# A change to a kernel

A Trainium2 kernel in raw Bass. Each change is traced through the code before it is run; then its result is given, and at the end why.

## The inputs

From the reference program:

~~~python
D_MODEL = 1024
BATCH = 1
SEQ = 512
DEPTH = 1
GRID_W = 64
CTX_LEN = 256
N_MIXERS = 4
D_FF = 4 * D_MODEL
N_MOD = 6
EPS = 1e-6
CONV_W = 3
HG_HEAD_DIM = 128
HG_HEADS = D_MODEL // HG_HEAD_DIM
HG_CHUNK = 32
S5_GROUP = 16
S5_GROUPS = D_MODEL // S5_GROUP
S5_STATE = 64
S5_DT_MIN = 1e-3
S5_DT_MAX = 1e-1
NA_HEADS = 16
NA_HEAD_DIM = D_MODEL // NA_HEADS
NA_ROWS = 8
NA_COLS = 16
NA_STRIP = 2 * NA_COLS
DEPTH_2 = 2
N_ATTN_HEADS = 8
HEAD_DIM = D_MODEL // 16
ATTN_DIM = N_ATTN_HEADS * HEAD_DIM
Q_BLOCK = 128
FORGET_BIAS_MEAN = 3.0
POOL_WINDOWS = (2, 4, 8, 16)
N_POOL_GROUPS = len(POOL_WINDOWS)
POOL_GROUP_DIM = D_MODEL // 8
POOL_DIM = N_POOL_GROUPS * POOL_GROUP_DIM
EVEN_IN_DIM = 3 * ATTN_DIM + N_ATTN_HEADS + POOL_DIM
EVEN_MIX_DIM = ATTN_DIM + POOL_DIM
CONV_DIM = D_MODEL
CONV_WIDTH = 31
D_FF_2 = 2816
FFN_CONV_WIDTH = 3
N_EVEN = (DEPTH_2 + 1) // 2
N_ODD = DEPTH_2 // 2
_drawn_inputs = setup_inputs
def setup_inputs(seed=0):
    out = dict(first_inputs(seed))
    for name, value in second_inputs(seed + 1).items():
        if name != "x":
            out[name + "_2"] = value
    return out
def setup_inputs(seed=0):
    import zlib
    import numpy as np
    out = dict(_drawn_inputs(seed))
    spreads = {}
    factors = {'norm_gains': 3.136,
     'even_q_norm_g_2': 6.268,
     'even_k_norm_g_2': 4.957,
     'odd_dw_b_2': 3.386,
     'odd_ln_b_2': 6.951,
     'ffn_conv_b_2': 3.341,
     'odd_norm_g_2': 3.405,
     'odd_ln_g_2': 3.218}
    for name, (base, spread) in spreads.items():
        noise = np.random.default_rng([zlib.crc32(name.encode()), seed]).standard_normal(out[name].shape)
        drawn = base * np.exp(spread * noise) if base else spread * noise
        out[name] = jnp.asarray(drawn.astype(out[name].dtype))
    for name, factor in factors.items():
        out[name] = (out[name] * factor).astype(out[name].dtype)
    return out
~~~

## The kernel

This version passes the check below. Parts that the changes do not touch are left out, as marked.

~~~python
from contextlib import ExitStack
import concourse.bass as bass
from concourse import mybir
F32 = mybir.dt.float32
F32R = mybir.dt.float32r
ALU = mybir.AluOpType
ACT = mybir.ActivationFunctionType
AX = mybir.AxisListType
ds = bass.ds
P = 128
T = 512
TB = T // P
D = 1024
DC = D // P
F1 = 4 * D
F2 = 2816
NG = F2 // P
HEADS, DH = 8, 64
WINDOWS = (2, 4, 8, 16)
WINDOW_STEPS = sum(w.bit_length() - 1 + w - 1 for w in WINDOWS)
TAPS = 31
PADU = TAPS - 1
TAPS_PE = (0, 3, 4, 4, 4, 5, 9, 13)
TAPS_ADD = (10, 10, 10, 10, 10, 10, 9, 7)
TAPS_EARLY = 10
TAPS_DVE = tuple(TAPS - a - b for a, b in zip(TAPS_PE, TAPS_ADD))
RING = 6
POOL_SUMS = 4
EPS = 1e-6
UW = 256
MASKED = 1e30
LN_EXP, SILU, SIGMOID = "natural_log_exp_and_others", "silu_and_others", "sigmoid_and_others"
U_SCIN, U_SCOUT, U_MLP = 0, 12, 16
U_EVEN = U_MLP + 32
U_EOUT = U_EVEN + 8
U_PW1 = U_EOUT + 4 + 34
U_PW2 = U_PW1 + 8
U_FFN = (U_EOUT + 4, U_PW2 + 4)
U_END = U_FFN[1] + 34
GROUPS = ((0, 4, 8), (4, 4, 8), (8, 3, 6))
ROWS, TILE_ROWS = {}, []
# ... lines 42 to 52 left out
VT = len(TILE_ROWS)
TILE_COL = [sum(TILE_ROWS[:t]) for t in range(VT)]
S_EPS, S_BF, S_CS, S_MOD, S_DUMP = 0, 1, 2, 10, 58
S_MN, S_RS, S_RR = 112, 120, 128
S_GS0, S_MG0, S_GS1, S_MG1, S_Q8 = 66, 74, 82, 90, 98
ST_X0, ST_Y0, ST_X1, ST_Y1, ST_X2, ST_F0, ST_X3, ST_F1 = range(8)
def summed(a):
    return (a // 2 + 1, (a + 1) // 2) if a < 8 else (a - 3, 4)
def window_mods(u):
    first = 8 + u + (u + 2) // 3
    return range(first, first + (2 if u % 3 == 0 else 1))
def scaled_tap(n, k):
    return sum(TAPS_ADD[:n]) + k
def added_tap(n, k):
    return scaled_tap(n, k) - n - 1
def program(nc, i, out):
    ctx = ExitStack()
    with ctx:
        base = (nc.sbuf_base + 63) // 64 * 64
        def at(name, kib, shape, dt=F32):
            return nc.alloc_sbuf_tensor_at(name, shape, dt, offset=base + int(kib * 1024))
        def sem(name):
            return ctx.enter_context(nc.semaphore(name))
        X = at("X", 0, [P, DC, T])
        XH = at("XH", 16, [P, DC, T], F32R)
        XL = at("XL", 32, [P, DC, T], F32R)
        OT = at("OT", 16, [P, TB, T])
        PS = at("PS", 24, [P, 4, T])
        HH = at("HH", 48, [P, 8, T], F32R)
        HL = at("HL", 64, [P, 8, T], F32R)
        VROW = at("VROW", 48, [P, VT, P])
        CR = at("CR", 48, [97, HEADS, T])
        UP = at("UP", 64, [P, 4, 16 + T])
        PA = at("PA", 72.5, [P, 2, 16 + T])
        RAW = at("RAW", 80, [P, 2, 8, UW])
        WH = at("WH", 96, [P, 2, 8, UW], F32R)
        WL = at("WL", 112, [P, 2, 8, UW], F32R)
        Y = at("Y", 128, [P, DC, T])
        XROW = at("XROW", 128, [P, TB, D])
        QK = at("QK", 128, [P, 8, T])
        UPAD = at("UPAD", 128, [P, DC, PADU + T])
        VCOL = at("VCOL", 145, [P, sum(TILE_ROWS)])
        MACC = at("MACC", 148.5, [P, 6 * D])
        SQT = at("SQT", 148.5, [P, 8, T])
        V = at("V", 164.5, [P, TB, T])
        CV = at("CV", 148.5, [P, DC, T])
        ARAW = at("ARAW", 172.5, [P, 2, 8, UW])
        FRAW = at("FRAW", 172.5, [P, 8, P])
        FH = at("FH", 176.5, [P, 8, P], F32R)
        FL = at("FL", 180.5, [P, 8, P], F32R)
        DG = at("DG", 172.5, [P, 2, max(TAPS_PE), P])
        PIVOT = at("PIVOT", 186.5, [P, T])
        CP = at("CP", 48, [P, 8, T])
        PRD = at("PRD", 64, [P, RING, T])
        SQS = at("SQS", 76, [P, T])
        WP = at("WP", 184.5, [P, 4, P])
        QS = at("QS", 172.5, [97, 2, T])
        KS = at("KS", 176.5, [97, 2, T])
        PR = at("PR", 180.5, [P, 2, T])
        PT = at("PT", 188.5, [P, 2, T])
        TA = at("TA", 188.5, [P, 2, T])
        TF = at("TF", 192.5, [P, 2, T])
        CA = at("CA", 188.5, [8, 2, 256 + T])
        ZP = at("ZP", 196.5, [P, 2, 2 + T])
        R = at("R", 200.75, [P, T])
        SQ = at("SQ", 202.75, [P, T])
        IDENT = at("IDENT", 204.75, [P, P])
        ONES = at("ONES", 205.25, [P, P])
        BD = at("BD", 205.75, [P, P])
        MASK = at("MASK", 206.25, [P, P])
        small = at("small", 206.75, [P, 136])
        PS_ = ctx.enter_context(nc.psum_tensor("PSUM", [P, 8, T], F32))
        ST_BANK, COL_BANK = 4, 5
        S_BANKS = (2, 3, 6, 7)
        TURN_BANKS, LAST_BANKS = (6, 7, 4, 5), (2, 3, 6, 7)
        TAP_BANKS, SUM_BANK, SQUARE_BANK = ((4, 5), (6, 7)), 4, 5
        def col(name, k=0, n=1):
            t, r = ROWS[name]
            return VCOL[:, ds(k + (TILE_COL[t] + r), n)] if not isinstance(k, int) else \
                VCOL[:, TILE_COL[t] + r + k:TILE_COL[t] + r + k + n]
        def sc_(k, n=1):
            return small[:, k:k + n]
# ... lines 135 to 154 left out
        s_fw, s_fh, s_fl, s_f = sem("forget_w"), sem("forget_w_hi"), sem("forget_w_lo"), sem("forget_logits")
        e_f, e_a, e_c, e_cr = sem("logit_biased"), sem("logit_act"), sem("cumsum_step"), sem("decay_rows")
        e_q, e_sq, s_hn, e_ln, e_r = (sem("qk_" + x) for x in ("chunk", "squared", "head_sum", "ln", "rms"))
        e_u, e_w = sem("pool_input"), sem("window_step")
        s_wp, e_mx, s_pm, e_ph = sem("pool_w"), sem("pool_mixed"), sem("pool_product"), sem("pool_hi")
        a_qk, a_row = sem("head_qk"), sem("head_decay_rows")
        a_s, a_min, a_e, a_rr = (sem("attn_" + x) for x in ("scores", "min", "exp", "recip"))
        a_t, a_tc, a_o, a_oe = (sem("attn_" + x) for x in ("turned", "copied", "out", "out_copied"))
# ... lines 163 to 176 left out
        def wview(name, layer=0):
            return i[name][layer].rearrange("(k p) n -> p k n", p=P)
        @block.sync
        def _(sp):
            def load(u, j, w, c0, k0=0, kn=8):
                if not (isinstance(u, int) and u < 2):
                    sp.wait_ge(s_lo, u * 2 - 2)
                sp.dma_start(RAW[:, j, 0:kn, :], w[:, k0:k0 + kn, ds(c0, UW)]).then_inc(s_raw[j], 16)
            def load_mod(a):
                if a in (3, 5, 7, 9):
                    sp.wait_ge(s_ap, summed(a - 2)[1])
                elif a >= 2:
                    sp.wait_ge(s_ad, summed(a - 2)[0])
                sp.dma_start(ARAW[:, a % 2], ada[:, :, a * UW:a * UW + UW]).then_inc(s_ar[a % 2], 16)
            ada = wview("ada_w")
            x_rows = i["x"][0].rearrange("(b p) d -> p b d", p=P)
            def rows(name, ap, n):
                t, r = ROWS[name]
                sp.dma_start(VROW[r:r + n, t, :], ap).then_inc(s_vin if t else s_vin0, 16)
            def r128(ap):
                return ap.rearrange("(r p) -> r p", p=P)
# ... lines 198 to 255 left out
                    load(it * 2 + (U_EVEN + j), j, ein, it * (2 * UW) + j * UW)
            for j in range(2):
                load(U_EVEN + 6 + j, j, ein, 1544 + j * UW)
            eout = wview("even_w_out_2")
            load(U_EOUT, 0, eout, 0)
            load(U_EOUT + 1, 1, eout, UW)
            sp.wait_ge(e_c, 11)
            sp.dma_start(CR[64:65, :, :], CA[:, 1, 256:256 + T]).then_inc(e_cr, 16)
            sp.dma_start(CR[96:97, :, :], CA[:, 1, 256:256 + T]).then_inc(e_cr, 16)
            load(U_EOUT + 2, 0, eout, 2 * UW)
            load(U_EOUT + 3, 1, eout, 3 * UW)
            def feed_forward(layer):
                up, down = wview("ffn_w_up_2", layer), wview("ffn_w_down_2", layer)
                u = U_FFN[layer]
                for first, steps, kn in GROUPS:
                    with sp.Fori(0, steps) as it:
                        load(it * 2 + u, 0, up, it * UW + first * UW)
                        load(it * 2 + (u + 1), 1, up, it * UW + (F2 + first * UW))
                    u += 2 * steps
                    with sp.Fori(0, 2) as it:
                        for j in range(2):
                            load(it * 2 + (u + j), j, down, it * (2 * UW) + j * UW, 2 * first, kn)
                    u += 4
            feed_forward(0)
            pw1, pw2 = wview("odd_w_pw1_2"), wview("odd_w_pw2_2")
            pw1 = pw1.rearrange("p k (h n) -> p k h n", h=2)
            for n in range(DC):
                sp.wait_ge(s_lo, (U_PW1 + n) * 2 - 2)
                sp.dma_start(RAW[:, n % 2, :, 0:P], pw1[:, :, 0, n * P:n * P + P]).then_inc(s_raw[n % 2], 16)
                sp.dma_start(RAW[:, n % 2, :, P:UW], pw1[:, :, 1, n * P:n * P + P]).then_inc(s_gate[n % 2], 16)
            with sp.Fori(0, 2) as it:
                for j in range(2):
                    load(it * 2 + (U_PW2 + j), j, pw2, it * (2 * UW) + j * UW)
            feed_forward(1)
            rows_out = out[0].rearrange("(b p) d -> p b d", p=P)
            for n in range(3):
                sp.wait_ge(s_yc, 2 * n + 4)
                sp.dma_start(rows_out[:, :, n * UW:n * UW + UW], XROW[:, :, n * UW:n * UW + UW]).then_inc(s_out, 16)
            for b in range(TB):
                sp.wait_ge(s_ya, b + 1)
                sp.dma_start(out[0, b * P:b * P + P, 3 * UW:D], XROW[:, b, 3 * UW:D]).then_inc(s_out, 16)
            sp.wait_ge(s_out, 16 * (3 + TB))
        @block.gpsimd
        def _(pool):
            for m, v in ((IDENT, 0.0), (ONES, 1.0), (BD, 0.0), (MASK, 0.0)):
                pool.memset(m[:, :], v).then_inc(s_const0, 1)
            pool.memset(sc_(S_EPS), EPS).then_inc(s_const, 1)
            pool.wait_ge(s_const0, 4)
            pool.affine_select(out=IDENT[:, :], in_=IDENT[:, :], compare_op=ALU.not_equal, fill=1.0, base=0,
                               pattern=[[-1, P]], channel_multiplier=1).then_inc(s_const, 1)
            pool.affine_select(out=MASK[:, :], in_=MASK[:, :], compare_op=ALU.is_ge, fill=MASKED, base=0,
                               pattern=[[-1, P]], channel_multiplier=1).then_inc(s_const, 1)
            for h in range(2):
                pool.wait_ge(s_const, 3 + h)
                pool.memset(BD[h * DH:h * DH + DH, h * DH:h * DH + DH], 1.0).then_inc(s_const, 1)
            pool.wait_ge(s_const, 5)
            pool.memset(ZP[:, :, 0:1], 0.0).then_inc(s_const, 1)
            pool.wait_ge(s_const, 6)
            pool.memset(ZP[:, :, T + 1:T + 2], 0.0).then_inc(s_const, 1)
            pool.wait_ge(s_mm, U_MLP + 32)
            pool.memset(UP[:, :, 0:16], 0.0).then_inc(s_zero, 1)
            pool.wait_ge(e_u, 4)
            pool.wait_ge(s_mm, U_EVEN + 8)
            step = 0
            for g, w in enumerate(WINDOWS):
                src, have = UP[:, g, :], 1
                while have < w:
                    last = 2 * have == w
                    lo = 16 if last else 2 * have - 1
                    dst = PS[:, g, :] if last else PA[:, step % 2, lo:]
                    if step:
                        pool.wait_ge(e_w, step)
                    pool.tensor_tensor(dst, src[:, lo:], src[:, lo - have:16 + T - have], ALU.add).then_inc(e_w, 1)
                    src, have, step = PA[:, step % 2, :], 2 * have, step + 1
            for g, w in enumerate(WINDOWS):
                for t in range(w - 1):
                    pool.wait_ge(e_w, step)
                    pool.tensor_scalar(PS[:, g, t:t + 1], PS[:, g, t:t + 1], float(w) / (t + 1), 0.0,
                                       ALU.mult, ALU.add).then_inc(e_w, 1)
                    step += 1
            pool.wait_ge(a_s, 8 * (HEADS // 2))
            pool.memset(MASK[:, :], -1.0 / P).then_inc(g_k, 1)
            def add_scaled(n):
                for k in range(1, TAPS_ADD[n]):
                    before = added_tap(n, k)
                    pool.wait_ge(g_p, scaled_tap(n, k) + 1)
                    if before:
                        pool.wait_ge(g_a, before)
                    pool.tensor_tensor(CP[:, n, :], CP[:, n, :], PRD[:, before % RING, :], ALU.add).then_inc(g_a, 1)
            def add_sums(n):
                pool.wait_ge(g_x, n + 1)
                pool.wait_ge(n_p, n - 1)
                pool.tensor_tensor(SQ[:, :], SQ[:, :], CV[:, n, :], ALU.add).then_inc(n_p, 1)
                pool.wait_ge(n_q, n + 1)
                pool.wait_ge(n_b, n - 1)
                pool.tensor_tensor(SQS[:, :], SQS[:, :], TA[:, n % 2, :], ALU.add).then_inc(n_b, 1)
            for n in range(4):
                add_scaled(n)
            pool.wait_ge(g_x, 2)
            pool.wait_ge(g_c, 1)
            pool.tensor_tensor(CP[:, 0, :], CV[:, 0, :], PIVOT[:, :], ALU.add).then_inc(g_z, 1)
            pool.tensor_tensor(CV[:, 1, :], CV[:, 1, :], PIVOT[:, :], ALU.add).then_inc(g_z, 1)
            add_scaled(4)
            pool.wait_ge(g_z, 2)
            pool.tensor_tensor(SQ[:, :], CP[:, 0, :], CV[:, 1, :], ALU.add).then_inc(n_p, 1)
            pool.wait_ge(n_q, 2)
            pool.tensor_tensor(SQS[:, :], TA[:, 0, :], TA[:, 1, :], ALU.add).then_inc(n_b, 1)
            add_scaled(5)
            add_sums(2)
            add_sums(3)
            add_scaled(6)
            add_sums(4)
            add_scaled(7)
        @block.scalar
        def _(act):
            def hi_half(u, j, half, kn=8):
                if half == 0:
                    if not (isinstance(u, int) and u < 2):
                        act.wait_ge(s_mm, u - 1)
                    act.wait_ge(s_raw[j], (u - j) * 8 + 16)
                    if isinstance(u, int) and U_PW1 <= u < U_PW2:
                        act.wait_ge(s_gate[j], (u - U_PW1 - j) * 8 + 16)
                a, b = (0, 4) if half == 0 else (4, kn)
                act.activation(WH[:, j, a:b, :], RAW[:, j, a:b, :], ACT.Copy).then_inc(s_hi, 1)
            def prep_late(u):
                hi_half(u, 1, 0)
                hi_half(u, 1, 1)
            def square(stat, m, src):
                q = 8 * stat + m
                act.wait_ge(s_xu, q + 1)
                if m_at_least(m, 2):
                    act.wait_ge(s_sqa, m + (9 * stat))
                act.activation(TF[:, m % 2 if isinstance(m, int) else 0, :], src, ACT.Square).then_inc(s_sqr, 1)
            def m_at_least(m, n):
                return not isinstance(m, int) or m >= n
            def rms(stat, scale):
                act.wait_ge(s_ss, stat + 1)
                act.activation(R[:, :], PS_[:, ST_BANK, :], ACT.Ln, bias=sc_(S_EPS), scale=scale).then_inc(s_ln, 1)
                act.wait_ge(s_ln, stat + 1)
                act.activation(R[:, :], R[:, :], ACT.Exp, scale=-0.5).then_inc(s_r, 1)
            def split_shift(m, gs, sh):
                for c in range(DC):
                    act.wait_ge(sp_t, 8 * m + c + 1)
                    act.activation(TF[:, c % 2, :], TA[:, c % 2, :], ACT.Identity, scale=sc_(gs + c),
                                   bias=sc_(sh + c)).then_inc(sp_y, 1)
                    act.wait_ge(sp_y, 8 * m + c + 1)
                    act.activation(XH[:, c, :], TF[:, c % 2, :], ACT.Copy).then_inc(sp_h, 1)
            def split(m, gain, k):
                for c in range(DC):
                    act.wait_ge(sp_t, 8 * m + c + 1)
                    act.activation(XH[:, c, :], TA[:, c % 2, :], ACT.Copy, scale=col(gain, k + c)).then_inc(sp_h, 1)
            act.wait_ge(s_ve, 1)
            act.activation(sc_(S_CS, 8), col("c", 0, 8), ACT.Silu).then_inc(s_cs, 1)
            act.preload_act_table_set(LN_EXP)
            for c in range(DC):
                square(ST_X0, c, X[:, c, :])
            act.wait_ge(s_const, 1)
            rms(ST_X0, 1.0 / D)
            for u in range(2):
                hi_half(u, u, 0)
                hi_half(u, u, 1)
# ... lines 417 to 446 left out
            for g in range(4):
                with act.Fori(0, 2) as it:
                    for j in range(2):
                        u = it * 2 + (U_MLP + 8 * g + j)
                        hi_half(u + 2, j, 0)
                        for c in range(2):
                            act.wait_ge(m_r, it * 4 + (8 * g + 2 * j + c + 1))
                            act.activation(TF[:, c, :], TA[:, c, :], ACT.Square).then_inc(m_f, 1)
                        hi_half(u + 2, j, 1)
                        for c in range(2):
                            act.wait_ge(m_f, it * 4 + (8 * g + 2 * j + c + 1))
                            act.activation(HH[:, ds(it * 4 + (2 * j + c), 1), :], TF[:, c:c + 1, :], ACT.Copy
                                           ).then_inc(m_h, 1)
                if g < 3:
                    with act.Fori(0, 2) as it:
                        for j in range(2):
                            u = it * 2 + (U_MLP + 8 * g + 4 + j)
                            hi_half(u + 2, j, 0)
                            hi_half(u + 2, j, 1)
            for u in range(U_MLP + 28, U_MLP + 32):
                if u < U_MLP + 31:
                    hi_half(u + 2, u % 2, 0)
                    hi_half(u + 2, u % 2, 1)
                for c in range(2):
                    n = 2 * (u - U_MLP - 28) + c
                    square(ST_Y1, n, Y[:, n, :])
            rms(ST_Y1, 1.0 / D)
            for c in range(DC):
                square(ST_X2, c, X[:, c, :])
            rms(ST_X2, 1.0 / D)
            act.wait_ge(s_fw, 16)
            act.activation(FH[:, :, :], FRAW[:, :, :], ACT.Copy).then_inc(s_fh, 1)
            split(2, "even_norm", 0)
            prep_late(U_EVEN + 1)
            act.wait_ge(e_f, 1)
            act.activation(CA[:, 0, 0:T], CA[:, 1, 0:T], ACT.Abs).then_inc(e_a, 1)
            act.wait_ge(e_a, 1)
            act.activation(CA[:, 0, 0:T], CA[:, 0, 0:T], ACT.Exp, scale=-1.0).then_inc(e_a, 1)
            act.wait_ge(e_a, 2)
            act.activation(CA[:, 0, 0:T], CA[:, 0, 0:T], ACT.Ln, bias=ONES[0:8, 0:1]).then_inc(e_a, 1)
            for u in range(U_EVEN, U_EVEN + 8):
                hi_half(u + 2, u % 2, 0)
                hi_half(u + 2, u % 2, 1)
                if u < U_EVEN + 4:
                    for c in range(2):
                        n = 2 * (u - U_EVEN) + c
                        act.wait_ge(e_q, n + 1)
                        act.activation(SQT[:, n, :], QK[:, n, :], ACT.Square).then_inc(e_sq, 1)
                else:
                    n0 = 2 * (u - U_EVEN - 4)
                    if n0 == 6:
                        act.wait_ge(e_cr, 32)
                    for n in (n0, n0 + 1):
                        act.wait_ge(s_hn, n + 1)
                        act.activation(SQT[:, n, :], PS_[:, 6 + n % 2, :], ACT.Ln, bias=sc_(S_EPS), scale=1.0 / DH
                                       ).then_inc(e_ln, 1)
                    for n in (n0, n0 + 1):
                        act.wait_ge(e_ln, n + 1)
                        act.activation(SQT[:, n, :], SQT[:, n, :], ACT.Exp, scale=-0.5).then_inc(e_r, 1)
            def decay_rows(n):
                act.wait_ge(e_cr, 32)
                act.wait_ge(a_qk, 2 * n + 2)
                act.activation(QS[64:65, n % 2, :], CR[64:65, n, :], ACT.Copy).then_inc(a_row, 1)
                act.activation(KS[96:97, n % 2, :], CR[96:97, n, :], ACT.Copy).then_inc(a_row, 1)
            decay_rows(0)
            decay_rows(1)
            for s in range(4 * HEADS + 2):
                if s < 4 * HEADS:
                    n = (s % 4 + 1) * P
                    act.wait_ge(a_min, s + 1)
                    if s >= 2:
                        act.wait_ge(a_t, s - 1)
                    act.activation(PR[:, s % 2, 0:n], PS_[:, S_BANKS[s % 4], 0:n], ACT.Exp, scale=-1.0,
                                   bias=sc_(S_MN + s % 8), accum_out=sc_(S_RS + s % 8)).then_inc(a_e, 1)
                if s >= 2:
                    k, n = s - 2, ((s - 2) % 4 + 1) * P
                    act.wait_ge(a_t, k + 1)
                    if k >= 2:
                        act.wait_ge(a_o, k - 1)
                    act.activation(PT[:, k % 2, 0:n], PS_[:, 4 + k % 2, 0:n], ACT.Copy).then_inc(a_tc, 1)
                if s % 4 == 1 and 5 <= s < 4 * HEADS - 4:
                    decay_rows(s // 4 + 1)
            for c in range(4):
                act.wait_ge(a_ot, 16)
                act.activation(XH[:, c, :], PS_[:, c, :], ACT.Copy).then_inc(a_h, 1)
            for g in range(4):
                act.wait_ge(s_pm, g + 1)
                act.activation(XH[:, 4 + g, :], PS_[:, 4 + g, :], ACT.Copy, scale=col("pool_scale", g)).then_inc(e_ph, 1)
            for u in range(U_EOUT, U_EOUT + 4):
                if u < U_EOUT + 3:
                    hi_half(u + 2, u % 2, 0)
                    hi_half(u + 2, u % 2, 1)
                for c in range(2):
                    n = 2 * (u - U_EOUT) + c
                    square(ST_F0, n, X[:, n, :])
            rms(ST_F0, 1.0 / D)
            def turned_copy(nth, n):
                b = nth % 2 * 2
                act.wait_ge(s_yt, nth + 1)
                act.activation(XROW[:, b:b + 2, n * UW:n * UW + UW],
                               PS_[:, TURN_BANKS[nth % 4], :].rearrange("p (b n) -> p b n", b=2), ACT.Copy
                               ).then_inc(s_yc, 1)
            def feed_forward(layer, next_stat):
                u = U_FFN[layer]
                t0 = 4 * 11 * layer
                act.preload_act_table_set(SILU)
                for first, steps, kn in GROUPS:
                    with act.Fori(0, steps) as it:
                        for j, half in ((0, 0), (1, NG)):
                            hi_half(it * 2 + (u + 2 + j), j, 0)
                            for c in range(2):
                                z = it * 4 + (t0 + 4 * first + 2 * j + c + 1)
                                act.wait_ge(f_z, z)
                                if j == 1:
                                    act.wait_ge(f_s, it * 2 + (t0 // 2 + 2 * first + c + 1))
                                act.activation(TA[:, c, :], ZP[:, c, 2:T + 2], ACT.Identity,
                                               scale=col(f"fw{layer}2", it * 2 + (half + 2 * first + c)),
                                               bias=col(f"fb{layer}", it * 2 + (half + 2 * first + c))).then_inc(f_t, 1)
                            hi_half(it * 2 + (u + 2 + j), j, 1)
                            for c in range(2):
                                if j == 0:
                                    act.wait_ge(f_y, it * 8 + (2 * t0 + 8 * first + 3 + c))
                                    act.activation(TF[:, c, :], TA[:, c, :], ACT.Silu).then_inc(f_s, 1)
                                else:
                                    act.wait_ge(f_p, it * 2 + (t0 // 2 + 2 * first + c + 1))
                                    act.activation(HH[:, ds(it * 2 + c, 1), :], TF[:, c:c + 1, :], ACT.Copy).then_inc(f_h, 1)
                    u += 2 * steps
                    last = first + steps == 11
                    if not last:
                        with act.Fori(0, 2) as it:
                            for j in range(2):
                                hi_half(it * 2 + (u + 2 + j), j, 0)
                                hi_half(it * 2 + (u + 2 + j), j, 1)
                    else:
                        if next_stat is not None:
                            act.preload_act_table_set(LN_EXP)
                        else:
                            for half in range(2):
                                turned_copy(half, 3)
                        for v in range(u, u + 4):
                            if v + 2 < U_END and not (next_stat is not None and v == u + 3):
                                hi_half(v + 2, v % 2, 0)
                                hi_half(v + 2, v % 2, 1)
                            if next_stat is not None:
                                for c in range(2):
                                    n = 2 * (v - u) + c
                                    square(next_stat, n, X[:, n, :])
                    u += 4
            split(3, "ffn_norm", 0)
            prep_late(U_FFN[0] + 1)
            feed_forward(0, ST_X3)
            rms(ST_X3, 1.0 / D)
            split(4, "odd_norm", 0)
            prep_late(U_PW1 + 1)
            def square_chunk(n):
                if n < 2:
                    act.wait_ge(g_z, n + 1)
                else:
                    act.wait_ge(g_x, n + 1)
                    if n <= POOL_SUMS + 2:
                        act.wait_ge(n_b, max(1, n - 2))
                    else:
                        act.wait_ge(n_s, n - POOL_SUMS - 2)
                act.activation(TA[:, n % 2, :], CV[:, n, :] if n else CP[:, 0, :], ACT.Square).then_inc(n_q, 1)
            act.preload_act_table_set(SIGMOID)
            for n in range(DC):
# ... lines 613 to 630 left out
                for k in range(TAPS_ADD[n]):
                    if n == DC - 1 and k == 5:
                        square_chunk(6)
                    tap, before = TAPS_DVE[n] + k, added_tap(n, k)
                    if k and before >= RING:
                        act.wait_ge(g_a, before - RING + 1)
                    act.activation(PRD[:, before % RING, :] if k else CP[:, n, :], UPAD[:, n, tap:tap + T], ACT.Copy,
# ... lines 638 to 679 left out
        def _(dve):
            tt, stt = dve.tensor_tensor, dve.scalar_tensor_tensor
            def lo_half(u, j, half, kn=8):
                dve.wait_ge(s_hi, u * 2 + (half + 1))
                a, b = (0, 4) if half == 0 else (4, kn)
                tt(WL[:, j, a:b, :], RAW[:, j, a:b, :], WH[:, j, a:b, :].bitcast(F32), ALU.subtract).then_inc(s_lo, 1)
            def prep_late(u):
                lo_half(u, 1, 0)
                lo_half(u, 1, 1)
            def clear_sum(stat):
                dve.memset(SQ[:, :], 0.0).then_inc(s_sqa, 1)
            def add_square(stat, m):
                dve.wait_ge(s_sqr, 8 * stat + m + 1)
                dve.wait_ge(s_sqa, 9 * stat + 1 + m)
                tt(SQ[:, :], SQ[:, :], TF[:, m % 2, :], ALU.add).then_inc(s_sqa, 1)
            def banks(j, c):
                return PS_[:, 2 * j + c, :]
            def mod_unit(a):
                dve.wait_ge(s_ar[a % 2], 16 * (a // 2 + 1))
                dst = MACC[:, a * UW:a * UW + UW]
                for k in range(8):
                    w, s = ARAW[:, a % 2, k, :], sc_(S_CS + k)
                    if k == 0:
                        dve.tensor_scalar(dst, w, s, None, ALU.mult).then_inc(s_as, 1)
                        continue
                    dve.wait_ge(s_as, 7 * (summed(a)[0] - 1) + k)
                    stt(dst, w, s, dst, ALU.mult, ALU.add).then_inc(s_as if k < 7 else s_ad, 1)
            def split(m, gs=None, gain=None, k=0):
                dve.wait_ge(s_r, (ST_X0, ST_X1, ST_X2, ST_F0, ST_X3, ST_F1)[m] + 1)
                def scaled(c):
                    tt(TA[:, c % 2, :], X[:, c, :], R[:, :], ALU.mult).then_inc(sp_t, 1)
                scaled(0)
                scaled(1)
                for c in range(DC):
# ... lines 714 to 716 left out
                    else:
                        stt(XL[:, c, :], TA[:, c % 2, :], col(gain, k + c), XH[:, c, :].bitcast(F32), ALU.mult,
                            ALU.subtract).then_inc(s_x, 1)
                    if c + 2 < DC:
# ... lines 721 to 723 left out
            def post_norm(stat, nth, gate):
                dve.wait_ge(s_r, stat + 1)
                clear_sum(stat + 1)
                tt(TA[:, 0, :], Y[:, 0, :], R[:, :], ALU.mult).then_inc(s_pn, 1)
                for c in range(DC):
                    if c + 1 < DC:
                        if c >= 1:
                            dve.wait_ge(s_xu, 8 * (stat + 1) + c)
                        tt(TA[:, (c + 1) % 2, :], Y[:, c + 1, :], R[:, :], ALU.mult).then_inc(s_pn, 1)
                    dve.wait_ge(s_pn, 8 * nth + c + 1)
                    stt(X[:, c, :], TA[:, c % 2, :], sc_(gate + c), X[:, c, :], ALU.mult, ALU.add).then_inc(s_xu, 1)
                    if c >= 1:
                        add_square(stat + 1, c - 1)
                add_square(stat + 1, DC - 1)
            def residual_window(u, j, n, stat=None, dst=X, first=False, prep=True):
                dve.wait_ge(s_mm, u + 1)
                for c in range(2):
                    d = dst[:, ds(n + c, 1), :] if not isinstance(n, int) else dst[:, n + c:n + c + 1, :]
                    src = PS_[:, 2 * j + c:2 * j + c + 1, :]
                    ins = dve.tensor_copy(d, src) if first else tt(d, src, d, ALU.add)
                    if stat is not None:
                        ins.then_inc(s_xu, 1)
                    elif c == 1:
                        ins.then_inc(s_ev, 1)
                if stat is not None:
                    dve.wait_ge(s_xu, 8 * stat + n + 2)
                    dve.tensor_copy(sc_(S_DUMP), sc_(S_EPS)).then_inc(s_ev, 1)
                if prep and not (stat is not None and n == 6):
                    lo_half(u + 2, j, 0)
                    lo_half(u + 2, j, 1)
# ... lines 754 to 778 left out
            dve.wait_ge(s_ac, 1)
            tt(sc_(S_MOD, 16), PS_[:, COL_BANK, 0:16], col("ada_b", 0, 16), ALU.add).then_inc(s_sm, 1)
            dve.wait_ge(s_sm, 1)
            dve.wait_ge(s_ve, VT)
            stt(sc_(S_GS0, 8), sc_(S_MOD + 8, 8), 1.0, col("gains", 0, 8), ALU.add, ALU.mult).then_inc(s_sm, 1)
            dve.tensor_scalar(sc_(S_Q8), col("q_g"), -DH ** -0.5, None, ALU.mult).then_inc(s_sm, 1)
            split(0)
            for u in range(12):
# ... lines 787 to 791 left out
                elif u % 3 == 1:
                    dve.wait_ge(s_ev, u)
                    for c in range(2):
                        tt(ZP[:, c, 1:T + 1], banks(j, c), TF[:, c, :], ALU.mult).then_inc(c_z, 1)
                    dve.wait_ge(c_z, 2 * step + 2)
                    dve.tensor_copy(sc_(S_DUMP), sc_(S_EPS)).then_inc(s_ev, 1)
                    for tap, off in ((0, 0), (2, 2)):
                        for c in range(2):
# ... lines 800 to 804 left out
                            stt(TA[:, c, :], ZP[:, c, off:off + T], col("sc_conv", 8 * tap + n), TA[:, c, :],
                                ALU.mult, ALU.add).then_inc(c_y, 1)
                else:
                    for c in range(2):
                        dve.wait_ge(c_y, 4 * step + 3 + c)
                        tt(TA[:, c, :], banks(j, c), TA[:, c, :], ALU.mult).then_inc(c_g, 1)
                    dve.wait_ge(c_g, 2 * step + 2)
                    dve.tensor_copy(sc_(S_DUMP), sc_(S_EPS)).then_inc(s_ev, 1)
# ... lines 813 to 822 left out
            for u in range(12, 16):
                residual_window(u, u % 2, 2 * (u - 12), ST_Y0, Y, first=True)
                if u == 14:
                    dve.wait_ge(s_ac, 2)
                    tt(sc_(S_MOD + 16, 32), PS_[:, COL_BANK, 16:48], col("ada_b", 16, 32), ALU.add).then_inc(s_sm, 1)
                    dve.wait_ge(s_sm, 4)
                    tt(sc_(S_MG0, 8), sc_(S_MOD + 16, 8), col("gains", 8, 8), ALU.mult).then_inc(s_sm, 1)
                    stt(sc_(S_GS1, 8), sc_(S_MOD + 32, 8), 1.0, col("gains", 16, 8), ALU.add, ALU.mult).then_inc(s_sm, 1)
                    tt(sc_(S_MG1, 8), sc_(S_MOD + 40, 8), col("gains", 24, 8), ALU.mult).then_inc(s_sm, 1)
                    dve.wait_ge(s_sm, 7)
            post_norm(ST_Y0, 0, S_MG0)
# ... lines 834 to 864 left out
            dve.wait_ge(s_f, 1)
            dve.tensor_scalar(CA[:, 1, 0:T], PS_[0:8, COL_BANK, :], small[0:8, S_BF:S_BF + 1], None, ALU.add
                              ).then_inc(e_f, 1)
            dve.wait_ge(e_a, 3)
# ... lines 869 to 872 left out
            for n in range(9):
                dve.wait_ge(e_c, n + 2)
                a, b = n % 2, (n + 1) % 2
                tt(CA[:, b, 256:256 + T], CA[:, a, 256:256 + T], CA[:, a, 256 - 2 ** n:256 + T - 2 ** n], ALU.add
                   ).then_inc(e_c, 1)
            for u in range(U_EVEN, U_EVEN + 8):
# ... lines 879 to 898 left out
                if k == 6:
                    dve.wait_ge(s_f, 1)
                    dve.memset(QS[64:97, :, :], 0.0).then_inc(s_zero, 1)
                    dve.memset(KS[64:97, :, :], 0.0).then_inc(s_zero, 1)
                    dve.wait_ge(s_zero, 3)
                    dve.memset(QS[96:97, :, :], 1.0)
                    dve.memset(KS[64:65, :, :], -1.0).then_inc(s_zero, 1)
            dve.wait_ge(e_r, 8)
            def scaled_head(n):
                lo, hi, pair = n % 2 * DH, n % 2 * DH + DH, n // 2
                if n >= 2:
                    dve.wait_ge(a_s, 4 * n - 4)
                stt(QS[0:DH, n % 2, :], QK[lo:hi, pair, :], small[lo:hi, S_Q8:S_Q8 + 1], SQT[lo:hi, pair, :],
                    ALU.mult, ALU.mult).then_inc(a_qk, 1)
                stt(KS[0:DH, n % 2, :], QK[lo:hi, pair + 4, :], col("k_g")[lo:hi, :], SQT[lo:hi, pair + 4, :],
                    ALU.mult, ALU.mult).then_inc(a_qk, 1)
            scaled_head(0)
            scaled_head(1)
            for s in range(4 * HEADS + 4):
                if s < 4 * HEADS:
                    n = (s % 4 + 1) * P
                    dve.wait_ge(a_s, s + 1)
                    dve.tensor_reduce(sc_(S_MN + s % 8), PS_[:, S_BANKS[s % 4], 0:n], AX.X, ALU.min).then_inc(a_min, 1)
                if 2 <= s < 4 * HEADS + 2:
                    dve.wait_ge(a_e, s - 1)
                    dve.reciprocal(sc_(S_RR + (s - 2) % 8), sc_(S_RS + (s - 2) % 8)).then_inc(a_rr, 1)
                if s >= 4:
# ... lines 926 to 928 left out
                    dve.tensor_scalar(OT[:, k % 4, k // 4 * DH:k // 4 * DH + DH], PS_[:, k % 2, 0:DH],
                                      sc_(S_RR + k % 8), None, ALU.mult).then_inc(a_oe, 1)
                if s % 4 == 0 and 4 <= s < 4 * HEADS - 4:
                    scaled_head(s // 4 + 1)
            for c in range(4):
                dve.wait_ge(a_h, c + 1)
                tt(XL[:, c, :], PS_[:, c, :], XH[:, c, :].bitcast(F32), ALU.subtract).then_inc(s_x, 1)
            dve.wait_ge(e_w, WINDOW_STEPS)
            for g, w in enumerate(WINDOWS):
                stt(UP[:, g, 16:], PS[:, g, :], 1.0 / w, UP[:, g, 16:], ALU.mult, ALU.subtract).then_inc(e_mx, 1)
            for g in range(4):
                dve.wait_ge(e_ph, g + 1)
                stt(XL[:, 4 + g, :], PS_[:, 4 + g, :], col("pool_scale", g), XH[:, 4 + g, :].bitcast(F32),
                    ALU.mult, ALU.subtract).then_inc(s_x, 1)
            clear_sum(ST_F0)
            for u in range(U_EOUT, U_EOUT + 4):
                residual_window(u, u % 2, 2 * (u - U_EOUT), ST_F0)
            def feed_forward(layer, next_stat):
# ... lines 947 to 949 left out
                for first, steps, kn in GROUPS:
                    with dve.Fori(0, steps) as it:
                        for j, half in ((0, 0), (1, NG)):
# ... lines 953 to 961 left out
                            for tap in (1, 0):
                                for c in range(2):
# ... lines 964 to 968 left out
                                    stt(TA[:, c, :], ZP[:, c, tap:tap + T],
                                        col(f"fw{layer}{tap}", it * 2 + (half + 2 * first + c)), TA[:, c, :],
                                        ALU.mult, ALU.add).then_inc(f_y, 1)
                            if j == 1:
                                for c in range(2):
                                    dve.wait_ge(f_y, y + 3 + c)
                                    dve.wait_ge(f_s, it * 2 + (t0 // 2 + 2 * first + c + 1))
                                    tt(TF[:, c, :], TF[:, c, :], TA[:, c, :], ALU.mult).then_inc(f_p, 1)
                            lo_half(it * 2 + (u + 2 + j), j, 1)
                            if j == 1:
# ... lines 979 to 1000 left out
            def pw1_window(n):
                j = n % 2
                dve.wait_ge(s_mm, U_PW1 + n + 1)
                dve.wait_ge(g_s, n + 1)
                tt(UPAD[:, n, PADU:], PS_[:, 2 * j, :], TF[:, j, :], ALU.mult).then_inc(g_u, 1)
                dve.wait_ge(g_u, n + 1)
                dve.tensor_copy(sc_(S_DUMP), sc_(S_EPS)).then_inc(s_ev, 1)
                lo_half(U_PW1 + n + 2, j, 0)
                lo_half(U_PW1 + n + 2, j, 1)
            def taps(n):
                done, single = sum(TAPS_DVE[:n]), n == DC - 1
                a, b = (PS_[:, bank, :] for bank in TAP_BANKS[n % 2])
                for tap in range(TAPS_DVE[n]):
                    if tap == TAPS_EARLY and n + 1 < DC:
                        pw1_window(n + 1)
                    src, w = UPAD[:, n, tap:tap + T], col("dw_w0", 8 * tap + n)
                    if tap == 0:
                        dve.tensor_scalar(b, src, w, col("dw_b", n), ALU.mult, ALU.add).then_inc(g_v, 1)
                        continue
                    if tap == 1 and n == 0:
                        dve.tensor_scalar(a, src, w, None, ALU.mult).then_inc(g_v, 1)
                        continue
                    if tap == 1 and not single:
                        dve.wait_ge(g_m, n)
                    if single:
                        dve.wait_ge(g_v, done + tap)
                    elif tap >= 2:
                        dve.wait_ge(g_v, done + (tap - 1))
                    acc = a if tap % 2 and not single else b
                    stt(acc, src, w, acc, ALU.mult, ALU.add).then_inc(g_v, 1)
                dve.wait_ge(g_v, done + TAPS_DVE[n])
                dve.wait_ge(g_a, added_tap(n, TAPS_ADD[n]))
                tt(CP[:, n, :], b, CP[:, n, :], ALU.add).then_inc(g_o, 1)
                dve.wait_ge(g_o, n + 1)
                if single:
                    dve.wait_ge(g_m, n)
                tt(CV[:, n, :], a, CP[:, n, :], ALU.add).then_inc(g_x, 1)
            dve.wait_ge(s_zero, 5)
            pw1_window(0)
# ... lines 1040 to 1042 left out
            dve.wait_ge(n_d, 1)
            stt(R[:, :], PS_[:, SQUARE_BANK, :], 1.0 / D, TF[:, 0, :], ALU.mult, ALU.subtract).then_inc(n_v, 1)
            def chunk(c):
                return CV[:, c, :] if c else CP[:, 0, :]
            def centred(c):
                stt(chunk(c), PS_[:, SUM_BANK, :], -1.0 / D, chunk(c), ALU.mult, ALU.add).then_inc(n_c, 1)
            def normed(c):
                dve.wait_ge(n_c, c + 1)
                tt(chunk(c), chunk(c), R[:, :], ALU.mult).then_inc(n_t, 1)
            centred(0)
            centred(1)
# ... lines 1054 to 1071 left out
            for b in range(TB):
                dve.wait_ge(s_yr, b + 1)
                tt(XROW[:, b, 3 * UW:D], PS_[:, LAST_BANKS[b], 0:UW], XROW[:, b, 3 * UW:D], ALU.add).then_inc(s_ya, 1)
        @block.tensor
        def _(pe):
            def product(u, j, mh, ml, kn=8, ready=None, base_=0):
                if not (isinstance(u, int) and u < 2):
                    pe.wait_ge(s_ev, u - 1)
                for k in range(kn):
# ... lines 1081 to 1090 left out
            def x_units(u0, n, base_):
                with pe.Fori(0, n // 2) as it:
                    for j in range(2):
                        product(it * 2 + (u0 + j), j, XH, XL, 8, s_x, base_)
            def h_units(u0, n, base_, kn=8):
                with pe.Fori(0, n // 2) as it:
                    for j in range(2):
                        product(it * 2 + (u0 + j), j, HH, HL, kn, s_h, base_)
            def keep_busy(n, bank=7):
                for _ in range(n):
                    pe.matmul(PS_[:, bank, :], IDENT[:, :], VCOL[:, 0:T], start=True, stop=True)
            def channel_sum(stat):
                pe.wait_ge(s_sqa, 9 * stat + 9)
                if stat:
                    pe.wait_ge(s_r, stat)
                pe.matmul(PS_[:, ST_BANK, :], ONES[:, :], SQ[:, :], start=True, stop=True).then_inc(s_ss, 1)
            def mod_product(a):
                pe.wait_ge(s_ar[a % 2], 16 * (a // 2 + 1))
                pe.wait_ge(s_cs, 1)
                for n in range(2):
                    for k in range(8):
                        mm = pe.matmul(PS_[:, COL_BANK, 2 * a + n:2 * a + n + 1], ARAW[:, a % 2, k, n * P:n * P + P],
                                       sc_(S_CS + k), start=(k == 0), stop=(k == 7))
                mm.then_inc(s_ap, 1)
# ... lines 1115 to 1176 left out
            def head_sums(n0):
                for n in (n0, n0 + 1):
                    pe.wait_ge(e_sq, n + 1)
                    if n >= 2:
                        pe.wait_ge(e_ln, n - 1)
                    pe.matmul(PS_[:, 6 + n % 2, :], BD[:, :], SQT[:, n, :], start=True, stop=True).then_inc(s_hn, 1)
# ... lines 1183 to 1203 left out
            keep_busy(3, 2)
            for s in range(4 * HEADS + 3):
                if s < 4 * HEADS:
                    h, qb, n = s // 4, s % 4, (s % 4 + 1) * P
                    pe.wait_ge(a_qk, 2 * h + 2)
                    pe.wait_ge(a_row, 2 * h + 2)
                    if s >= 4:
                        pe.wait_ge(a_e, s - 3)
                    bank = PS_[:, S_BANKS[s % 4], :]
                    pe.matmul(bank[:, 0:n], QS[:, h % 2, qb * P:qb * P + P], KS[:, h % 2, 0:n], start=True, stop=True)
                    pe.matmul(bank[:, n - P:n], IDENT[:, :], MASK[:, :], start=False, stop=True,
                              skip_group_check=True).then_inc(a_s, 1)
                if 2 <= s < 4 * HEADS + 2:
                    k = s - 2
                    pe.wait_ge(a_e, k + 1)
# ... lines 1219 to 1246 left out
            def feed_forward(layer):
                u, h = U_FFN[layer], 40 + 22 * layer
                for first, steps, kn in GROUPS:
                    x_units(u, 2 * steps, 32 if layer == 0 else 56)
                    u += 2 * steps
                    if layer == 0 or first + steps < 11:
                        h_units(u, 4, h + 2 * first, kn)
                    else:
                        last_columns(u, h + 2 * first, kn)
                    u += 4
            def turned(nth, n):
                for half in range(2):
                    bank = TURN_BANKS[(nth + half) % 4]
                    for b in range(2):
                        for c in range(2):
                            tr = pe.transpose(PS_[:, bank, b * UW + c * P:b * UW + c * P + P],
                                              X[:, 2 * n + c, (2 * half + b) * P:(2 * half + b) * P + P], IDENT[:, :])
                    tr.then_inc(s_yt, 1)
# ... lines 1265 to 1295 left out
            def taps(n):
# ... lines 1297 to 1302 left out
                for k in range(TAPS_PE[n]):
                    pe.wait_ge(g_d, first + (k + 1))
                    tap = TAPS - TAPS_PE[n] + k
                    mm = pe.matmul(o, DG[:, n % 2, k, :], UPAD[:, n, tap:tap + T], start=(k == 0),
                                   stop=(n == 1 and k == TAPS_PE[n] - 1))
                if n >= 2:
                    mm = pe.matmul(o, MASK[:, :], CV[:, 0, :], start=False, stop=True)
                mm.then_inc(g_m, 1)
            def unit_with_taps(n):
                u, j = U_PW1 + n, n % 2
                pe.wait_ge(s_ev, u - 1)
                for k in range(8):
                    if k == 0 or k == 4:
                        pe.wait_ge(s_lo, u * 2 + (k // 4 + 1))
                    if k == 4 and n >= 2:
                        taps(n - 1)
                    pe.wait_ge(s_x, 40 + k + 1)
# ... lines 1320 to 1371 left out
_INS = ["x", "c", "ada_w", "ada_b", "norm_gains", "mlp_w_in", "mlp_w_out", "sc_w_in", "sc_conv", "sc_w_out",
# ... lines 1373 to 1376 left out
def kernel(**inputs):
# ... lines 1378 to 1382 left out
    for name in _INS:
        a = _np.ascontiguousarray(inputs[name])
        arrays[f"in_{name}"] = a
        args[name] = nc.dram_tensor(f"in_{name}", a.shape, mybir.dt.from_np(a.dtype), kind="ExternalInput").ap()
    out = nc.dram_tensor("out", (1, T, D), F32, kind="ExternalOutput").ap()
# ... lines 1388 to 1391 left out
~~~

## The check

Each version is built for the chip and then run in the instruction-level simulator with its race detector on. The run must end, and the outputs must be finite and agree with the reference within bounds. A version can fail by a data race, a semaphore race, a deadlock, NaN or inf, wrong values, a read of memory that it has not written, or a refusal by the build. The simulator fills memory that was never written with NaN and refuses most reads of bytes that still belong to an earlier tile. The race detector takes semaphore waits and drains, with what follows from them, as order. Queue order serves between TensorE's matmuls and transposes, except in the row-tile case below; on another engine it does not order a compute instruction's write after an earlier compute instruction's read, whatever the distance. It also counts as data races, when nothing orders them, two engines on one PSUM bank and 32-partition quadrant, reads included; two matmuls from different row tiles of one tiling mode into one bank and quadrant; and two Pool instructions in which different Q7 cores both read or both write the same 16 partitions, the cores being counted from each operand's start partition. A wait on an engine's compute instruction covers its earlier compute instructions. Most reads of SBUF or PSUM bytes last written under another tensor's name are refused, padding included.

## Change 1, to the kernel above

~~~diff
--- before.py
+++ after.py
@@ -333,6 +333,14 @@
                     pool.tensor_scalar(PS[:, g, t:t + 1], PS[:, g, t:t + 1], float(w) / (t + 1), 0.0,
                                        ALU.mult, ALU.add).then_inc(e_w, 1)
                     step += 1
+            pool.wait_ge(e_w, WINDOW_STEPS)
+            for n in range(2, HEADS):
+                pool.wait_ge(e_cr, 32)
+                pool.wait_ge(a_qk, 2 * n + 2)
+                pool.wait_ge(a_row, 2 * n)
+                pool.tensor_scalar(QS[64:65, n % 2, :], CR[64:65, n, :], 1.0, 0.0, ALU.mult, ALU.add).then_inc(a_row, 1)
+                pool.wait_ge(a_row, 2 * n + 1)
+                pool.tensor_scalar(KS[96:97, n % 2, :], CR[96:97, n, :], 1.0, 0.0, ALU.mult, ALU.add).then_inc(a_row, 1)
             pool.wait_ge(a_s, 8 * (HEADS // 2))
             pool.memset(MASK[:, :], -1.0 / P).then_inc(g_k, 1)
             def add_scaled(n):
@@ -524,8 +532,6 @@
                     if k >= 2:
                         act.wait_ge(a_o, k - 1)
                     act.activation(PT[:, k % 2, 0:n], PS_[:, 4 + k % 2, 0:n], ACT.Copy).then_inc(a_tc, 1)
-                if s % 4 == 1 and 5 <= s < 4 * HEADS - 4:
-                    decay_rows(s // 4 + 1)
             for c in range(4):
                 act.wait_ge(a_ot, 16)
                 act.activation(XH[:, c, :], PS_[:, c, :], ACT.Copy).then_inc(a_h, 1)
~~~

### Trace

1. The diff.
- Hunk 1 (Pool): after the window scaling it adds a wait `e_w >= WINDOW_STEPS`. A loop for n = 2..7 then copies `CR[64:65, n]` to `QS[64:65, n%2]` and `CR[96:97, n]` to `KS[96:97, n%2]` by `tensor_scalar`. It waits on `e_cr`, `a_qk` and `a_row`, and increments `a_row` twice per trip.
- Hunk 2 (ScalarE): it removes `decay_rows(s // 4 + 1)`, which ran at s = 5, 9, ..., 25 (n = 2..7), along with its `e_cr` and `a_qk` waits. `decay_rows(0)` and `decay_rows(1)` stay.

2. `e_w` count. The doubling steps are 1+2+3+4 = 10 and the edge steps are 1+3+7+15 = 26, so 36 in all. `WINDOW_STEPS` sums the same terms to 36, and the printed increments are all Pool's. The new wait is met exactly when the last edge scaling finishes.

3. Does `a_row` keep one meaning with two incrementing engines? ScalarE brings it to 4.
- Pool trip n=2 waits `a_row >= 4`, makes it 5, waits 5, makes it 6.
- Trip n=4 waits 8, makes 9, then 10.
- Trip n=7 waits 14, makes 15, then 16.

TensorE waits `2h + 2`: 2 at h=0, 4 at h=1, 6 at h=2, 16 at h=7. Pool cannot increment before ScalarE's fourth, so no threshold can be met by a mixed set.

4. Can Pool overwrite a row TensorE still reads? At n=2, slot 0 belonged to head 0. Pool waits `a_qk >= 6`, which comes from `scaled_head(2)`, and that waited `a_s >= 4`, the end of head 0 (s = 0..3). At n=5 `a_qk >= 12` stands behind `a_s >= 16`, the end of head 3. At n=7 `a_s >= 24` ends head 5. The reads are over in each case.

5. Writes to the same rows. VectorE's zeroing `QS[64:97]`, `KS[64:97]` and its later 1.0 and -1.0 memsets precede all `scaled_head` calls, so the `a_qk` wait covers them. `scaled_head` itself writes partitions 0..63. ScalarE's rows for heads 0 and 1 are covered by `a_row >= 4`, and Pool's earlier rows by `a_row >= 2n`.

6. Are the source bytes CR's own? The two DMAs fill rows 64 and 96 for all 8 heads and bring `e_cr` to 32, which Pool awaits. CR occupies 48 to 64 KiB; the window buffers lie at 24, 64 and 72.5 KiB. The next users, HH and CP, come after attention: TensorE's s=28 needs `a_row >= 16`, then `a_s` leads through `a_min` to ScalarE and later work. The moved reads finish before any overwrite.

7. Could Pool's cores collide? Counted from the operand's start, a one-row operand at partition 64 belongs to core 0, whereas a full 128-row window operand puts core 4 on 64..79. The Trainium skill's GPSIMD page warns that consecutive Pool instructions do not synchronise the cores. Here the `e_w >= 36` wait orders all window work first. QS and KS copies touch different 16-row groups (64..79 and 96..111), with `a_row` waits between them too. The later full memset of `MASK` waits `a_s >= 32`, which follows TensorE's wait for `a_row >= 16`; the last copies are complete.

8. Is there a cycle? Window work needs `e_u` 4 and `s_mm` at `U_EVEN + 8`, both projection work ahead of attention. Then Pool at n=2 needs `scaled_head(2)`, issued by VectorE at s=4 after `a_s >= 4`. TensorE may run s=4..7 with `a_row` 4, so VectorE advances; s=8 needs Pool's 6. At the last trip `scaled_head(7)` is issued at s=24 behind `a_s >= 24`, and TensorE needs 16 only at s=28. Nothing Pool waits for needs its own pending increment. Part of VectorE's turn (lines 926 to 928) is left out.

9. Operands. All are fp32 in SBUF, starts 64 and 96, one row each, none in PSUM, which the Trainium skill bars to this engine. The same scalar form already appears on Pool. Multiplying by 1.0 and adding 0.0 keeps finite fp32 values, so scores are unchanged.

10. Removed block. ScalarE's dropped `a_qk` wait guarded only those copies; its exp still waits `a_min` and `a_t`, and PT still waits `a_tc`'s producers and `a_o`. No printed ScalarE access loses its order.

11. Weighing: no fault emerged. The riskiest access is the one-row Pool write after full-width window operations, closed by `pool.wait_ge(e_w, WINDOW_STEPS)`; the shared `a_row` is closed by `pool.wait_ge(a_row, 2 * n)`. The forecast is a pass.

Verdict before the run: it passes the check (chance of passing: 90 in 100).

### Result

The version passed the check. It also gave the right result on a Trainium2 chip.

## Why change 1 passed

A near version failed with a data race:

~~~text
RaceCondition: Serialization hazard (Pool instruction with Q7 core 4 reading SBUF partitions 64-79 then Pool instruction with Q7 core 0 reading SBUF partitions 64-79): the earlier instruction is Pool instruction #53 and engine Pool is only synchronized with Pool instructions through #52 when the current instruction issues; two Q7 cores both reading, or both writing, the same 16 SBUF partitions at the same time can corrupt data and hang the Pool engine (seen on trn2 hardware). Make the Pool engine wait for the earlier instruction's completion before it issues the current one.
Earlier instruction:
[cut]
~~~

From that version to this one:

~~~diff
--- before.py
+++ after.py
@@ -334,8 +334,11 @@
                                        ALU.mult, ALU.add).then_inc(e_w, 1)
                     step += 1
+            pool.wait_ge(e_w, WINDOW_STEPS)
             for n in range(2, HEADS):
                 pool.wait_ge(e_cr, 32)
                 pool.wait_ge(a_qk, 2 * n + 2)
+                pool.wait_ge(a_row, 2 * n)
                 pool.tensor_scalar(QS[64:65, n % 2, :], CR[64:65, n, :], 1.0, 0.0, ALU.mult, ALU.add).then_inc(a_row, 1)
+                pool.wait_ge(a_row, 2 * n + 1)
                 pool.tensor_scalar(KS[96:97, n % 2, :], CR[96:97, n, :], 1.0, 0.0, ALU.mult, ALU.add).then_inc(a_row, 1)
             pool.wait_ge(a_s, 8 * (HEADS // 2))
~~~

The easiest place to break was the first added copy, which reads `CR[64:65, n, :]` after Pool's window work. Cores are counted from the operand's start, so core 0 serves partition 64 here, while in a full-width `PS[:, g, t:t + 1]` scaling core 4 serves 64–79. The rule, from the message, is that two Q7 cores must not both read the same 16 partitions unless Pool waits for the earlier instruction. The Trainium skill's GPSIMD page agrees that consecutive Pool instructions are no barrier between cores.

Each scaling waits `e_w` for its predecessors only, so in the near version no Pool wait covers the last of the 36 before the first `QS` copy. Its message says Pool was synchronised only through #52 when #53 mattered; #53 is likely that last edge scaling, and the later instruction likely the first `QS` copy. `pool.wait_ge(e_w, WINDOW_STEPS)` covers it.

The `a_row` waits do not bear on this fault. `pool.wait_ge(a_row, 2 * n)` keeps Pool's increments from standing in for ScalarE's towards TensorE's wait of 4, but the printed `a_qk` wait already implies it. For n = 2, VectorE issues `scaled_head(2)` at s = 4, after `dve.wait_ge(a_s, s + 1)`, so `a_qk >= 6` implies `a_s >= 5`, and TensorE's s = 4 waits `a_row >= 4` (removal of that wait alone: not run).

The trace in hindsight. The forecast was right, and for the right cause. Step 7 decided it: core 4 against core 0 on 64..79, closed by the wait for 36. Step 2's count holds (10 + 26 = 36), and step 3 is right that Pool cannot increment `a_row` before ScalarE's fourth; its closing words are loose, since the thresholds from 6 to 16 count both engines' increments and only 2 and 4 are ScalarE's alone. The order that step 11 credits to `pool.wait_ge(a_row, 2 * n)` already followed from the `a_qk` wait. One side remark in step 10 is false: "PT still waits `a_tc`'s producers". The printed waits before the `PT` copy are `a_t` at k + 1 and `a_o` at k - 1; `a_tc` is what that copy itself increments. Step 8 left VectorE's unprinted lines open; the pass settles that no deadlock occurs in the simulator, and the chip gave the right result.

To carry over. When one-row work starting at a high partition moves to Pool, count cores from each operand's start and check that the last earlier full-width Pool instruction, not just its predecessors, is waited for. When the moved work increments a semaphore that another engine also increments, check that the first engine's share is complete beforehand.
